# A change to a kernel

A Trainium2 kernel in Tile. Each change is traced through the code before it is run; then its result is given, and at the end why.

## The inputs

From the reference program:

~~~python
D_MODEL = 1024
BATCH = 1
SEQ = 512
DEPTH = 1
D_PLE = 256
M_HEADS = 4
M_QK = 128
M_V = 256
M_WIDTH = M_HEADS * M_V
M_CHUNK = 64
CONV_W = 4
A_HEADS = 8
A_DH = 64
A_WIDTH = A_HEADS * A_DH
IDX_HEADS = 8
IDX_DH = 64
TOPK_MAX = 256
Q_BLOCK = 128
REL_BUCKETS = 32
REL_MAX_DIST = 128
D_MIX = M_WIDTH + A_WIDTH
EPS = 1e-6
PROJ_SIZES = [
    M_HEADS * M_QK,
    M_HEADS * M_QK,
    M_WIDTH,
    M_WIDTH,
    M_WIDTH,
    2 * M_HEADS,
    A_WIDTH,
    A_WIDTH,
    A_WIDTH,
    A_WIDTH,
    IDX_HEADS * IDX_DH,
    IDX_DH,
    IDX_HEADS,
]
PROJ_TOTAL = int(sum(PROJ_SIZES))
SPLIT_POINTS = [int(v) for v in np.cumsum(PROJ_SIZES)[:-1]]
kernel_name = "hybrid_mlstm_dsa_parallel_heads"
_drawn_inputs = setup_inputs
def setup_inputs(seed: int = 0) -> dict:
    key = jax.random.key(seed)
    ks = jax.random.split(key, 16)
    f32 = jnp.float32
    x = jax.random.normal(ks[0], (BATCH, SEQ, D_MODEL), f32)
    p = jax.random.normal(ks[1], (DEPTH, BATCH, SEQ, D_PLE), f32)
    w_in = jax.random.normal(ks[2], (DEPTH, D_MODEL, PROJ_TOTAL), f32) * D_MODEL ** -0.5
    i_bias = 0.1 * jax.random.normal(ks[3], (DEPTH, M_HEADS), f32)
    f_bias = jnp.linspace(3.0, 6.0, M_HEADS, dtype=f32)[None] + 0.1 * jax.random.normal(ks[4], (DEPTH, M_HEADS), f32)
    b_gate = jnp.concatenate([i_bias, f_bias], axis=-1)
    conv_w = jax.random.normal(ks[5], (DEPTH, CONV_W, 2 * M_HEADS * M_QK), f32) * CONV_W ** -0.5
    w_out = jax.random.normal(ks[6], (DEPTH, D_MIX, D_MODEL), f32) * D_MIX ** -0.5
    norm_in = 1.0 + 0.1 * jax.random.normal(ks[7], (DEPTH, D_MODEL), f32)
    m_norm = 1.0 + 0.1 * jax.random.normal(ks[8], (DEPTH, M_WIDTH), f32)
    rel_bias = 0.5 * jax.random.normal(ks[9], (REL_BUCKETS, A_HEADS), f32)
    w_ple = jax.random.normal(ks[10], (DEPTH, D_PLE, D_MODEL), f32) * D_PLE ** -0.5
    w_ple_gate = jax.random.normal(ks[11], (DEPTH, D_MODEL, D_MODEL), f32) * D_MODEL ** -0.5
    norm_final = 1.0 + 0.1 * jax.random.normal(ks[12], (D_MODEL,), f32)
    return {"x": x, "p": p, "w_in": w_in, "b_gate": b_gate, "conv_w": conv_w, "w_out": w_out,
            "norm_in": norm_in, "m_norm": m_norm, "rel_bias": rel_bias, "w_ple": w_ple,
            "w_ple_gate": w_ple_gate, "norm_final": norm_final}
def setup_inputs(seed=0):
    import zlib
    import numpy as np
    out = dict(_drawn_inputs(seed))
    spreads = {}
    factors = {}
    for name, (base, spread) in spreads.items():
        noise = np.random.default_rng([zlib.crc32(name.encode()), seed]).standard_normal(out[name].shape)
        drawn = base * np.exp(spread * noise) if base else spread * noise
        out[name] = __import__('jax').numpy.asarray(drawn.astype(out[name].dtype))
    for name, factor in factors.items():
        out[name] = (out[name] * factor).astype(out[name].dtype)
    return out
~~~

## The kernel

This version passes the check below. Parts that the changes do not touch are left out, as marked.

~~~python
import heapq
import math
from contextlib import ExitStack
from itertools import chain
import numpy as np
import concourse.bass as bass
import concourse.tile as tile
from concourse import mybir
from concourse.masks import make_identity
from concourse._compat import with_exitstack
F32 = mybir.dt.float32
F32R = mybir.dt.float32r
AF = mybir.ActivationFunctionType
OP = mybir.AluOpType
PSUM = bass.MemoryType.PSUM
DRAM = bass.MemoryType.DRAM
P = 128
S = 512
D = 1024
NT = S // P
KT = D // P
MH, MQK, MV = 4, 128, 256
AH, DH = 8, 64
IH, IDH = 8, 64
TOPK = min(256, S // 4)
BUCKETS, MAXDIST = 32, 128
DPLE = 256
EPS = 1e-6
NTMP, NKEEP = 8, 37
COST_SC, COST_CV, COST_TK, COST_MX, RATE_M, RATE_A = 1.7, 2.0, 3.0, 2.0, 4.0, 2.8
NR, NW, ND, NS = 3, 4, 4, 1
QK0 = 10
POOLW = (0, 1, 2)
LAG1, LAG2, SW = 2, 1, 1664
BIG = 1e30
C_MQ, C_MK, C_MV, C_MO, C_MZ = 0, 512, 1024, 2048, 3072
C_IF = 4096
C_AQ, C_AK, C_AV, C_AZ = 4104, 4616, 5128, 5640
C_IQ, C_IK, C_IW = 6152, 6664, 6728
@with_exitstack
def block_kernel(ctx: ExitStack, tc: tile.TileContext, x, p, w_in, b_gate, conv_w, w_out, norm_in,
                 m_norm, rel_bias, w_ple, w_ple_gate, norm_final, buckets, out):
    nc = tc.nc
    V, A, G, T = nc.vector, nc.scalar, nc.gpsimd, nc.tensor
    def pool(name, bufs=1, space=None):
        kw = {} if space is None else {"space": space}
        return ctx.enter_context(tc.tile_pool(name=name, bufs=bufs, **kw))
    cp = pool("const")
    wp = pool("weights")
    sp = pool("slots")
    dp = pool("scratch", space=DRAM)
    pp = pool("psum", space=PSUM)
    def urgent():
        return tc.high_priority(offset=4000)
    def slot(tag, bufs, dtype=F32, shape=(P, S), name=None):
        return sp.tile(list(shape), dtype, tag=tag, bufs=bufs, name=name or tag)
    def tmp(name, dtype=F32, shape=(P, S)):
        return slot("t", NTMP, dtype, shape, name)
    def keep(name, dtype=F32, shape=(P, S)):
        return slot("L", NKEEP, dtype, shape, name)
    def mm_bank(name):
        return pp.tile([P, S], F32, tag="mm", bufs=4, name=name)
    def x_bank(name, shape=(P, S)):
        return pp.tile(list(shape), F32, tag="x", bufs=4, name=name)
    def col(name, n=1, bufs=1):
        return cp.tile([P, n], F32, tag=name, bufs=bufs, name=name)
    def f(ap):
        return ap.bitcast(F32)
# ... lines 69 to 73 left out
    vrows = cp.tile([48, P], F32, name="vrows")
# ... lines 75 to 78 left out
    ident = cp.tile([P, P], F32, name="ident")
# ... lines 80 to 82 left out
    vcols = cp.tile([P, 56], F32, name="vcols")
    def g_in(kt):
        return vcols[:, kt:kt + 1]
    def g_m4(c):
        return vcols[:, 48 + c:49 + c]
    def cw(j, c):
        return vcols[:, 16 + 8 * j + c:17 + 8 * j + c]
    uH = sp.tile([P, KT, S], F32R, tag="uH", bufs=1, name="uH")
    uL = sp.tile([P, KT, S], F32R, tag="uL", bufs=1, name="uL")
    ss = cp.tile([P, NT, 4], F32, name="ss")
    KP = 2
    plan, loaded, ready, count = [], {}, {}, [0, 0, 0]
    def slab(src, k0, nk, cols):
        plan.append(([src[k0 * P:(k0 + nk) * P, c:c + m] for c, m in cols], nk))
    def load(k):
        srcs, nk = plan[k]
        n = sum(src.shape[1] for src in srcs)
        raw = wp.tile([P, KP * S], F32, tag="raw", bufs=NR, name="raw")[:, 0:nk * n].rearrange("p (k n) -> p k n", n=n)
        o = 0
        for src in srcs:
            m = src.shape[1]
            nc.sync.dma_start(raw[:, :, o:o + m], src.rearrange("(k p) c -> p k c", p=P))
            o += m
        loaded[k] = raw
    def split(k):
        raw = loaded.pop(k)
        nk, n = raw.shape[1:]
        h = wp.tile([P, KP * S], F32R, tag="wh", bufs=NW, name="wh")[:, 0:nk * n].rearrange("p (k n) -> p k n", n=n)
        l = wp.tile([P, KP * S], F32R, tag="wl", bufs=NW, name="wl")[:, 0:nk * n].rearrange("p (k n) -> p k n", n=n)
        A.activation(h, raw, AF.Copy)
        V.tensor_tensor(l, raw, f(h), OP.subtract)
        ready[k] = h, l
    def feed(k):
        while count[0] < min(k + ND + 1, len(plan)):
            while count[1] <= count[0] - NR:
                split(count[1])
                count[1] += 1
            load(count[0])
            count[0] += 1
        while count[1] < min(k + NS + 1, len(plan)):
            split(count[1])
            count[1] += 1
    def piece():
        k = count[2]
        feed(k)
        count[2] += 1
        return ready.pop(k)
    back, credit, clock, due = [], [0.0], [0], []
    def later(n, fn, *args):
        heapq.heappush(due, (clock[0] + n, len(order), fn, args))
        order.append(None)
    order = []
    def tick():
        clock[0] += 1
        while due and due[0][0] <= clock[0]:
            _, _, fn, args = heapq.heappop(due)
            fn(*args)
        credit[0] += 1.0
        while back and credit[0] >= 0.0:
            g = back[0]
            cost = next(g, None)
            if cost is None:
                back.remove(g)
            else:
                credit[0] -= cost
        if not back:
            credit[0] = 0.0
    def pair(b):
        return [(C_AQ + P * b, P), (C_AK + P * b, P)]
    for cols in ([(C_IQ, S)], [(C_MQ, S)], [(C_MK, S)], [(C_MV, S)], [(C_MV + S, S)], [(C_MO, S)], [(C_MZ, S)],
                 [(C_MO + S, S)], [(C_MZ + S, S)], [(C_AV, S)], pair(0), pair(1), pair(2), [(C_AZ, S)], pair(3)):
        nk = KP * S // sum(m for _, m in cols)
        for k0 in range(0, KT, nk):
            slab(w_in[0], k0, nk, cols)
    for c in range(2):
        for k0 in range(0, 12, KP):
            slab(w_out[0], k0, KP, [(c * S, S)])
    for c in range(2):
        slab(w_ple[0], 0, 2, [(c * S, S)])
        for k0 in range(0, KT, KP):
            slab(w_ple_gate[0], k0, KP, [(c * S, S)])
    def dense_fm(nb, evac, tok0=0, name="fm"):
        nt = S - tok0
        banks = [mm_bank(f"{name}{b}") for b in range(nb)]
        k0 = 0
        while k0 < KT:
            h, l = piece()
            nk = h.shape[1]
            for b in range(nb):
                bs = slice(b * P, (b + 1) * P)
                for k in range(nk):
                    kt = k0 + k
                    T.matmul(banks[b][:, 0:nt], h[:, k, bs], uH[:, kt, tok0:], start=(kt == 0), stop=False)
                    T.matmul(banks[b][:, 0:nt], h[:, k, bs], uL[:, kt, tok0:], start=False, stop=False)
                    T.matmul(banks[b][:, 0:nt], l[:, k, bs], uH[:, kt, tok0:], start=False, stop=(kt == KT - 1))
                    if kt == KT - 1:
                        evac(b, banks[b])
                    tick()
                    yield
            k0 += nk
    def dense_tm(aH, aL, kts, evac, name="tm"):
        banks = [mm_bank(f"{name}{i}") for i in range(NT)]
        for k0 in range(0, len(kts), KP):
            sub = kts[k0:k0 + KP]
            h, l = piece()
            for i in range(NT):
                for k, kt in enumerate(sub):
                    first = k0 + k == 0
                    last = k0 + k == len(kts) - 1
                    T.matmul(banks[i], aH(kt, i), h[:, k, :], start=first, stop=False)
                    T.matmul(banks[i], aH(kt, i), l[:, k, :], start=False, stop=False)
                    T.matmul(banks[i], aL(kt, i), h[:, k, :], start=False, stop=last)
                    if last:
                        evac(i, banks[i])
                    tick()
                    yield
    def run(*gens):
        for g in gens:
            for _ in g:
                pass
    def weave(main, fill, rate):
        due = 0.0
        for k, _ in enumerate(main):
            due += rate(k)
            while due >= 1.0:
                due -= 1.0
                next(fill, None)
        run(fill)
    def u_h(kt, i):
        return uH[:, kt, i * P:(i + 1) * P]
    def u_l(kt, i):
        return uL[:, kt, i * P:(i + 1) * P]
    gb = cp.tile([P, 2], F32, name="gb")
# ... lines 216 to 218 left out
    NM = 108
    wv = w_in[0].rearrange("(k p) c -> p k c", p=P)
    qi, iqp, iqw, xt = {}, {}, {}, {}
    def evac_iq(b, ps):
        n = S - P
        for s in range(2):
            h = 2 * b + s
            t = qi[h] = keep(f"qi{h}", F32R, (P, n))
            me, other = slice(64 * s, 64 * s + 64), slice(64 - 64 * s, 128 - 64 * s)
            with urgent():
                A.activation(t[me, :], ps[me, 0:n], AF.Copy, scale=IDH ** -0.5)
                V.scalar_tensor_tensor(t[other, :], ps[me, 0:n], IDH ** -0.5, f(t[me, :]),
                                       op0=OP.mult, op1=OP.subtract)
    def iq_step(b, kt):
        h, l = iqw[kt // KP]
        k, bs, n = kt % KP, slice(b * P, (b + 1) * P), S - P
        if b not in iqp:
            iqp[b] = mm_bank(f"iq{b}")
        T.matmul(iqp[b][:, 0:n], h[:, k, bs], uH[:, kt, P:], start=(kt == 0), stop=False)
        T.matmul(iqp[b][:, 0:n], l[:, k, bs], uH[:, kt, P:], start=False, stop=False)
        T.matmul(iqp[b][:, 0:n], h[:, k, bs], uL[:, kt, P:], start=False, stop=(kt == KT - 1))
    def misc_step(kt):
        T.matmul(mps[0:NM, :], mh[:, kt, :], uH[:, kt, :], start=(kt == 0), stop=False)
        T.matmul(mps[0:NM, :], ml[:, kt, :], uH[:, kt, :], start=False, stop=False)
        T.matmul(mps[0:NM, :], mh[:, kt, :], uL[:, kt, :], start=False, stop=(kt == KT - 1))
    def turn(kt, i):
        T.transpose(xt[kt][:, i * P:(i + 1) * P], xs[i][kt // 4][:, (kt % 4) * P:(kt % 4 + 1) * P], ident)
    def spread(i):
        T.transpose(rps[:, i * P:(i + 1) * P], ss[:, i, 3:4].to_broadcast([P, P]), ident)
    def weights(kt):
        q, k = kt // KP, kt % KP
        if k == 0:
            iqw[q] = [wp.tile([P, KP, S], F32R, tag=t, bufs=NW, name=t) for t in ("wh", "wl")]
        h, l = iqw[q]
        A.activation(h[:, k, :], loaded[q][:, k, :], AF.Copy)
        (G if kt in POOLW else V).tensor_tensor(l[:, k, :], loaded[q][:, k, :], f(h)[:, k, :], OP.subtract)
    us = {}
    def scaled(kt):
        us[kt] = tmp("u")
        V.scalar_tensor_tensor(us[kt], xt[kt], g_in(kt), rB, op0=OP.mult, op1=OP.mult)
    def high(kt):
        A.activation(uH[:, kt, :], us[kt], AF.Copy)
    def low(kt):
        V.tensor_tensor(uL[:, kt, :], us.pop(kt), f(uH[:, kt, :]), OP.subtract)
    load(0)
    load(1)
    EN = mybir.EngineType
    with tc.manual_schedule(engines={EN.PE, EN.DVE, EN.Activation, EN.Pool}):
        for kt in range(4):
# ... lines 268 to 298 left out
        for kt in range(KT):
# ... lines 300 to 308 left out
            if kt == 0:
                mraw = wp.tile([P, KT, 80], F32, tag="raw", bufs=NR, name="mraw")
# ... lines 311 to 316 left out
            if kt == 3:
                mh = wp.tile([P, KT, NM], F32R, tag="wh", bufs=NW, name="mh")
                ml = wp.tile([P, KT, NM], F32R, tag="wl", bufs=NW, name="ml")
                G.memset(f(mh)[:, :, 76:104], 0.0)
                G.memset(f(ml)[:, :, 76:104], 0.0)
                for a, b, n in ((0, 0, 76), (104, 76, 4)):
                    A.activation(mh[:, :, a:a + n], mraw[:, :, b:b + n], AF.Copy)
                    G.tensor_tensor(ml[:, :, a:a + n], mraw[:, :, b:b + n], f(mh)[:, :, a:a + n], OP.subtract)
            for b in range(min(kt + 1, 4)):
                for k in range(kt if b < kt or kt >= 4 else 0, kt + 1):
                    iq_step(b, k)
            if kt == 2:
# ... lines 329 to 335 left out
            if kt == 6:
                for q in range(4):
                    loaded.pop(q)
                count[:] = [4, 4, 4]
                feed(3)
        misc_step(6)
        misc_step(7)
    ctx.enter_context(tc.manual_schedule(engines={EN.PE, EN.DVE, EN.Activation, EN.Pool}))
    for b in range(4):
        evac_iq(b, iqp[b])
    k1 = keep("ik1", F32R)
    k2 = keep("ik2", F32R)
    rw = [keep(f"rows{r}") for r in range(4)]
    with urgent():
        for o in (0, 64):
            A.activation(k1[o:o + 64, :], mps[0:64, :], AF.Copy)
            V.tensor_tensor(k2[o:o + 64, :], mps[0:64, :], f(k1[0:64, :]), OP.subtract)
        A.activation(rw[0][64:76, :], mps[64:76, :], AF.Identity, bias=gb[64:76, 0:1], scale=gb[64:76, 1:2])
        A.activation(rw[0][96:108, :], mps[96:108, :], AF.Identity, bias=gb[96:108, 0:1])
    iwt = cp.tile([P, NT, 12], F32, name="iwt")
    rb = cp.tile([BUCKETS, AH], F32, name="rb")
    nc.sync.dma_start(rb, rel_bias)
    oh = tmp("oh", shape=(BUCKETS, S))
    nc.sync.dma_start(oh, buckets)
    tv = sp.tile([P, SW], F32, tag="sH", bufs=1, name="tv")[0:AH, 0:S]
    V.memset(tv[:, 256:S], BIG)
    tdram = dp.tile([AH, P, S], F32, name="tdram")
    def prepare():
        yield 4.0
        iw_ps = x_bank("iw_ps")
        for i in range(1, NT):
            T.transpose(iw_ps[:, i * 12:(i + 1) * 12], rw[0][64:76, i * P:(i + 1) * P], ident[64:76, 64:76])
        yield 1.0
        V.tensor_copy(iwt[:, 1:, :], iw_ps[:, 12:48].rearrange("p (i c) -> p i c", c=12))
        tv_ps = x_bank("tv_ps")
        T.matmul(tv_ps[0:AH, :], rb, oh, start=True, stop=True)
        yield 2.0
        V.tensor_copy(tv[:, 0:256], tv_ps[0:AH, 0:256])
        yield 2.0
        nc.scalar.dma_start(tdram[:, :, 0:384],
                            tv[:, 0:384].rearrange("h (o c) -> h o c", o=1).to_broadcast([AH, P, 384]))
    def load_bias():
        t = sp.tile([P, AH, 2 * P], F32, tag="tz", bufs=1, name="tz")
        nc.scalar.dma_start(t, bass.AP(tensor=tdram.tensor, offset=tdram.offset + P - 1,
                                     ap=[[S - 1, P], [P * S, AH], [1, 2 * P]]))
        return t
    mqk = {}
    def conv(c, raw):
        y = mqk[c]
        for j in range(1, 4):
            V.scalar_tensor_tensor(y[:, j:], raw[:, 0:S - j], cw(3 - j, c), y[:, j:], op0=OP.mult, op1=OP.add)
            yield COST_CV
        A.activation(raw, y, AF.Tanh, scale=0.5)
        yield COST_CV
        V.scalar_tensor_tensor(y, raw, 1.0, y, op0=OP.add, op1=OP.mult)
        yield 1.0
    def evac_qk(c0):
        def go(b, ps):
            c = c0 + b
            y = mqk[c] = keep(f"mqk{c}")
            raw = keep(f"raw{c}")
            A.activation(raw, ps, AF.Copy)
            A.activation(y, ps, AF.Copy, scale=cw(3, c))
            back.insert(len(back) - 1, conv(c, raw))
        return go
# ... lines 401 to 404 left out
    OFF = [0, 512, 896, 1152]
    adram = dp.tile([MH, 1280], F32, name="adram")
    def sequences():
        A.activation(fr[1], fr[0], AF.Abs)
        A.activation(fr[2], fr[1], AF.Exp, scale=-1.0)
        yield 3.0
        A.activation(fr[1], fr[2], AF.Ln, bias=1.0)
        yield 3.0
        V.scalar_tensor_tensor(lr[2], fr[0], 0.0, fr[1], op0=OP.min, op1=OP.subtract)
        yield 1.0
        V.tensor_tensor_scan(lr[1], lr[2], lr[0], 0.0, op0=OP.add, op1=OP.max)
        yield 2.0
        arow = sp.tile([P, SW], F32, tag="sL", bufs=1, name="arow")
# ... lines 418 to 429 left out
        def summed(sc, r, i, h):
            w = iwt[:, i, h:h + 1]
            if h == 0:
                V.tensor_scalar(sc, r, w, None, op0=OP.mult)
            else:
                V.scalar_tensor_tensor(sc, r, w, sc, op0=OP.mult, op1=OP.add)
        def causal(sc, i):
            G.affine_select(out=sc[:, i * P:], in_=sc[:, i * P:], compare_op=OP.is_ge, fill=-1e38, base=0,
                            pattern=[[-1, P]], channel_multiplier=1)
# ... lines 439 to 451 left out
    def topk():
        for r in range(TOPK // 8):
            for i in range(1, NT):
                m8 = col(f"m8_{i}", 8, bufs=2)
                V.max(out=m8, in_=sel[i])
                V.match_replace(out=sel[i], in_to_replace=m8, in_values=sel[i], imm_value=-3e38)
                yield COST_TK
        for i in range(1, NT):
            V.tensor_scalar(sel[i], sel[i], -2e38, BIG, op0=OP.is_gt, op1=OP.mult)
            yield 1.0
        ended[0] = True
    back += [prepare(), scores(), sequences(), topk()]
    run(dense_fm(4, evac_qk(0), name="mq"), dense_fm(4, evac_qk(4), name="mk"))
    vH, vL = {}, {}
    def evac_mv(c):
        def go(i, ps):
            for d, dd in ((0, vH), (1, vL)):
                dd[i, c] = keep(f"v{d}_{i}_{c}", F32R, (P, 2, MV + 2))
            src = ps.rearrange("p (h v) -> p h v", h=2)
            G.memset(f(vH[i, c])[:, :, MV:], 1.0)
            G.memset(f(vL[i, c])[:, :, MV:], 0.0)
            A.activation(vH[i, c][:, :, 0:MV], src, AF.Copy)
            later(1, V.tensor_tensor, vL[i, c][:, :, 0:MV], src, f(vH[i, c])[:, :, 0:MV], OP.subtract)
        return go
    for c in range(2):
        run(dense_tm(u_h, u_l, list(range(KT)), evac_mv(c), name="mv"))
    gcol = cp.tile([P, 2, NT, MH], F32, name="gcol")
# ... lines 479 to 495 left out
    def evac_o(b0):
        def ev(b, ps):
            go[b0 + b] = keep(f"go{b0 + b}")
            A.activation(go[b0 + b], ps, AF.Tanh, scale=0.5)
        return ev
    def evac_z(b0):
        def ev(b, ps):
            sz = tmp("sz")
            g = go[b0 + b]
            A.activation(sz, ps, AF.Tanh, scale=0.5)
            later(1, V.scalar_tensor_tensor, sz, sz, 1.0, ps, OP.add, OP.mult)
            later(2, V.scalar_tensor_tensor, g, g, 1.0, sz, OP.add, OP.mult)
        return ev
    def gates_oz(c):
        yield from dense_fm(4, evac_o(4 * c), name="o")
        yield from dense_fm(4, evac_z(4 * c), name="z")
    mixH, mixL = {}, {}
    def split_mix(h):
        for c in (2 * h, 2 * h + 1):
            mixH[c], mixL[c] = keep(f"mixH{c}", F32R), keep(f"mixL{c}", F32R)
            A.activation(mixH[c], go[c], AF.Copy)
            yield COST_MX
            V.tensor_tensor(mixL[c], go[c], f(mixH[c]), OP.subtract)
            yield COST_MX
    qkH, qkL = {}, {}
    def split_qk(h):
        for c in (h, 4 + h):
            y = mqk.pop(c)
            qkH[c], qkL[c] = keep(f"qkH{c}", F32R), keep(f"qkL{c}", F32R)
            A.activation(qkH[c], y, AF.Copy)
            later(2, V.tensor_tensor, qkL[c], y, f(qkH[c]), OP.subtract)
    ex, sHL = {}, {}
    def decays_load(h, j):
        n = S - j * P
        e = ex[h, j] = tmp("e", shape=(P, n))
        nc.scalar.dma_start(e, bass.AP(tensor=adram.tensor, offset=adram.offset + h * 1280 + OFF[j],
                                       ap=[[0, P], [1, n]]))
    def decays(h, j):
        e = ex[h, j]
        G.affine_select(out=e[:, 0:P], in_=e[:, 0:P], compare_op=OP.is_ge, fill=-BIG, base=0,
                        pattern=[[1, P]], channel_multiplier=-1)
        later(2, A.activation, e, e, AF.Exp, gcol[:, 0, j, h:h + 1])
    def state_scores(h, j):
        if j == 0:
            sHL[h] = [sp.tile([P, SW], F32R, tag=t, bufs=1, name=t) for t in ("sH", "sL")]
# ... lines 541 to 544 left out
        ps = x_bank("st_ps", (P, n))
# ... lines 546 to 552 left out
    def numerators(h, i):
        sH, sL = sHL[h]
        c = h // 2
        ps = x_bank("nm_ps", (P, MV + 2))
        for j in range(i + 1):
            o = OFF[j] + (i - j) * P
            aH, aL = sH[:, o:o + P], sL[:, o:o + P]
            bH, bL = vH[j, c][:, h % 2, :], vL[j, c][:, h % 2, :]
            T.matmul(ps, aH, bH, start=(j == 0), stop=False)
            T.matmul(ps, aH, bL, start=False, stop=False)
            T.matmul(ps, aL, bH, start=False, stop=(j == i))
        st = col("st", 4, bufs=4)
        hm = tmp("hm", shape=(P, MV))
        def squares():
            A.activation(st[:, 0:1], ps[:, MV:MV + 1], AF.Square, scale=EPS ** 0.5)
            A.activation(hm, ps[:, 0:MV], AF.Square, scale=MV ** -0.5, accum_out=st[:, 1:2])
        def factor():
            V.scalar_tensor_tensor(st[:, 2:3], st[:, 0:1], gcol[:, 1, i, h:h + 1], st[:, 1:2], op0=OP.max, op1=OP.add)
            G.tensor_tensor(st[:, 3:4], st[:, 2:3], neghalf[:, 0:1], OP.pow)
        def turned():
            hp = x_bank("hp_ps", (P, MV))
            for q in range(2):
                T.transpose(hp[:, q * P:(q + 1) * P], hm[:, q * P:(q + 1) * P], ident)
            later(1, gate, hp)
        def gate(hp):
            for q in range(2):
                g = go[2 * h + q][:, i * P:(i + 1) * P]
                V.scalar_tensor_tensor(g, hp[:, q * P:(q + 1) * P], g_m4(2 * h + q), g, op0=OP.mult, op1=OP.mult)
            if i == NT - 1:
                back.insert(0, split_mix(h))
        later(1, squares)
        later(2, factor)
        later(4, A.activation, hm, ps[:, 0:MV], AF.Copy, 0.0, st[:, 3:4])
        later(6, turned)
    def mlstm():
        steps = [(fn, h, k) for h in range(MH) for fn in (state_scores, numerators) for k in range(NT)]
        for k, (fn, h, i) in enumerate(steps):
            fn(h, i)
            for ahead, prep in ((1, decays), (2, decays_load)):
                if k + ahead < len(steps) and steps[k + ahead][0] is state_scores:
                    later(1, prep, *steps[k + ahead][1:])
            if fn is numerators and i == 0 and h < MH - 1:
                later(2, split_qk, h + 1)
            yield
    az = {}
    def evac_az(b, ps):
        sg = tmp("sgz")
        az[b] = keep(f"az{b}")
        A.activation(sg, ps, AF.Tanh, scale=0.5)
        later(1, V.scalar_tensor_tensor, az[b], sg, 1.0, ps, OP.add, OP.mult)
    av = {}
    def evac_av(i, ps):
        t = av[i] = sp.tile([P, AH, 2 * DH], F32R, tag="av", bufs=NT, name=f"av{i}")
        src = ps.rearrange("p (h d) -> p h d", h=AH)
        A.activation(t[:, :, 0:DH], src, AF.Copy)
        later(1, V.tensor_tensor, t[:, :, DH:], src, f(t)[:, :, 0:DH], OP.subtract)
    aq, ak1, ak2 = {}, {}, {}
    def evac_aqk(pair):
        def go(b, ps):
            for s in range(2):
                me, other = slice(64 * s, 64 * s + 64), slice(64 - 64 * s, 128 - 64 * s)
                h = 2 * pair + s
                if b == 0:
                    t = aq[h] = keep(f"aq{h}", F32R)
                    A.activation(t[me, :], ps[me, :], AF.Copy, scale=-DH ** -0.5)
                    later(1, V.scalar_tensor_tensor, t[other, :], ps[me, :], -DH ** -0.5, f(t[me, :]), OP.mult, OP.subtract)
                else:
                    t1, t2 = ak1[h], ak2[h] = keep(f"ak1_{h}", F32R), keep(f"ak2_{h}", F32R)
                    for o in (me, other):
                        A.activation(t1[o, :], ps[me, :], AF.Copy)
                    for o in (me, other):
                        later(2, V.tensor_tensor, t2[o, :], ps[me, :], f(t1[me, :]), OP.subtract)
        return go
    def attention():
        units = [(h, i) for h in range(AH) for i in range(NT)]
        prob, pt, ha = {}, {}, {}
        def masks(h, i):
            n = (i + 1) * P
            t = prob[h, i] = tmp("pr", shape=(P, n))
            if i > 1:
                G.tensor_scalar(t[:, 0:n - 256], sel[i][:, 0:n - 256], tz[:, h, 0:1], None, op0=OP.add)
            if i > 0:
                V.tensor_tensor(t[:, n - 256:], sel[i][:, n - 256:], tz[:, h, :], OP.add)
        def logits(h, i):
            n = (i + 1) * P
            ps = x_bank("lg_ps", (P, n))
            lhs = aq[h][:, i * P:n]
            T.matmul(ps, lhs, ak1[h][:, 0:n], start=True, stop=False)
            T.matmul(ps, lhs, ak2[h][:, 0:n], start=False, stop=True)
            sm = col("sm", 4, bufs=6)
            t = prob[h, i]
            def least():
                V.tensor_tensor_reduce(t, ps, tz[:, h, P:] if i == 0 else t, 1.0, 3e38, OP.add, OP.min, sm[:, 0:1])
            def norm():
                V.reciprocal(sm[:, 2:3], sm[:, 1:2])
                if i % 2 == 0:
                    V.tensor_scalar(t, t, sm[:, 2:3], None, op0=OP.mult)
            later(1, least)
            later(2, lambda: A.activation(t, t, AF.Exp, bias=sm[:, 0:1], scale=-1.0, accum_out=sm[:, 1:2]))
            later(3, norm)
            if i % 2:
                later(4, A.activation, t, t, AF.Copy, 0.0, sm[:, 2:3])
        def turned(t, i):
            return bass.AP(tensor=t.tensor, offset=t.offset + P * i, ap=[list(t.ap[0]), [3 * P, i + 1], [1, P]])
        def flip(h, i):
            if i == 0:
                pt[h] = [sp.tile([P, SW], F32R, tag=n, bufs=1, name=n) for n in ("sH", "sL")]
            tH, tL = pt[h]
            pr = prob.pop((h, i))
            ps = x_bank("pt_ps", (P, i + 1, P))
            for j in range(i + 1):
                T.transpose(ps[:, j, :], pr[:, j * P:(j + 1) * P], ident)
            later(1, A.activation, turned(tH, i), ps, AF.Copy)
            later(2, V.tensor_tensor, turned(tL, i), ps, f(turned(tH, i)), OP.subtract)
        def values(h):
            tH, tL = pt.pop(h)
            op = x_bank("av_ps")
            for j in range(NT):
                w, js = av[j][:, h, :], slice(4 * P * j, 4 * P * j + S - j * P)
                T.matmul(op[:, j * P:], w, tH[:, js], start=(j == 0), stop=False)
                T.matmul(op[:, j * P:], w, tL[:, js], start=False, stop=(j == NT - 1))
            b, s = h // 2, h % 2
            if s == 0:
                ha[b] = keep(f"ha{b}")
            lo = tmp("lo", shape=(DH, S))
            later(1, A.activation, lo, op[DH:, :], AF.Copy)
            later(2, V.tensor_tensor, ha[b][s * DH:(s + 1) * DH, :], op[0:DH, :], lo, OP.add)
        def close(b):
            c = 8 + b
            mixH[c] = keep(f"mixH{c}", F32R)
            mixL[c] = keep(f"mixL{c}", F32R)
            V.scalar_tensor_tensor(az[b], ha.pop(b), 0.5, az[b], op0=OP.mult, op1=OP.mult)
            later(1, A.activation, mixH[c], az[b], AF.Copy)
            later(2, V.tensor_tensor, mixL[c], az[b], f(mixH[c]), OP.subtract)
        n = len(units)
        masks(*units[0])
        for k in range(n + LAG1 + LAG2):
            if k < n:
                logits(*units[k])
            if k + 1 < n:
                later(1, masks, *units[k + 1])
            q = k - LAG1 - LAG2
            if q >= 0 and q % NT == NT - 1:
                values(q // NT)
                if q // NT % 2:
                    later(4 if q // NT > 1 else 26, close, q // NT // 2)
            if 0 <= k - LAG1 < n:
                flip(*units[k - LAG1])
            yield
    def attention_in(b):
        return dense_fm(2, evac_aqk(b), name="aqk")
    hs, xr = {}, {}
    def evac_out(c):
        def ev(i, ps):
            t = hs[i, c] = keep(f"h{i}_{c}")
            V.tensor_tensor(t, ps, xr[c][:, i, :], OP.add)
            if c:
                later(2, turn_h, c, i, mm_bank("hT_ps").rearrange("p (k t) -> p k t", t=P))
        return ev
    def project(c):
        yield from dense_tm(lambda kt, i: mixH[kt][:, i * P:(i + 1) * P], lambda kt, i: mixL[kt][:, i * P:(i + 1) * P],
                            list(range(12)), evac_out(c), name="wo")
    def load_residual(c):
        t = xr[c] = sp.tile([P, NT, S], F32, tag="tz", bufs=1, name=f"xr{c}")
        nc.sync.dma_start(t, x[0, :, c * S:(c + 1) * S].rearrange("(i p) c -> p i c", p=P))
# ... lines 718 to 723 left out
            decays_load(0, 1)
        if k == QK0 + 18:
            decays(0, 0)
    weave(mlstm(), chain(gates_oz(1), dense_tm(u_h, u_l, list(range(KT)), evac_av, name="av"), attention_in(0),
                         attention_in(1)), lambda k: RATE_M)
    while not ended[0]:
        tick()
    out0 = project(0)
    weave(attention(), chain(attention_in(2), dense_fm(4, evac_az, name="az"), attention_in(3),
                             (next(out0) for _ in range(40))), lambda k: RATE_A)
    load_residual(0)
    plt = sp.tile([P, SW], F32, tag="sH", bufs=1, name="plt")
# ... lines 736 to 738 left out
    hH = sp.tile([P, KT, S], F32R, tag="uH", bufs=1, name="hH")
    hL = sp.tile([P, KT, S], F32R, tag="uL", bufs=1, name="hL")
    pH, pL = {}, {}
    def turn_h(c, i, ps):
        for k in range(4):
            T.transpose(ps[:, k, :], hs[i, c][:, k * P:(k + 1) * P], ident)
        dst = (slice(None), slice(4 * c, 4 * c + 4), slice(i * P, (i + 1) * P))
        later(1, A.activation, hH[dst], ps, AF.Copy)
        later(2, V.tensor_tensor, hL[dst], ps, f(hH[dst]), OP.subtract)
    def turns():
        for i in range(NT):
            turn_h(0, i, x_bank("hT_ps", (P, 4, P)))
            yield 4.0
        for k in range(2):
            ps = x_bank(f"ppt{k}")
            for i in range(NT):
                T.transpose(ps[:, i * P:(i + 1) * P], pl[:, i, k * P:(k + 1) * P], ident)
            pH[k], pL[k] = keep(f"pH{k}", F32R), keep(f"pL{k}", F32R)
            later(1, A.activation, pH[k], ps, AF.Copy)
            later(2, V.tensor_tensor, pL[k], ps, f(pH[k]), OP.subtract)
            yield 4.0
    ple = {}
    def ple_product(c):
        h, l = piece()
        for i in range(NT):
            ps = ple[i, c] = x_bank(f"ple{i}_{c}")
            for k in range(2):
                ts = slice(i * P, (i + 1) * P)
                T.matmul(ps, pH[k][:, ts], h[:, k, :], start=(k == 0), stop=False)
                T.matmul(ps, pH[k][:, ts], l[:, k, :], start=False, stop=False)
                T.matmul(ps, pL[k][:, ts], h[:, k, :], start=False, stop=(k == 1))
                tick()
# ... lines 771 to 773 left out
    gf = sp.tile([P, SW], F32, tag="sL", bufs=1, name="gf")
# ... lines 775 to 777 left out
    def gated(i, c, ps, o, n, acc, wait):
        sg = tmp("sgg", shape=(P, n))
        t = hs[i, c][:, o:o + n]
        A.activation(sg, ps[:, o:o + n], AF.Tanh, scale=0.5)
        def add():
            V.scalar_tensor_tensor(sg, sg, 1.0, ple[i, c][:, o:o + n], op0=OP.add, op1=OP.mult)
            V.scalar_tensor_tensor(t, sg, 0.5, t, op0=OP.mult, op1=OP.add)
            if wait:
                later(2, square)
            else:
                square()
        def square():
            A.activation(sg, t, AF.Square, scale=D ** -0.5, accum_out=acc)
# ... lines 791 to 794 left out
    def evac_gate0(i, ps):
        gated(i, 0, ps, 0, S, fs[i][:, 0:1], True)
        later(4, V.tensor_tensor, hs[i, 0], hs[i, 0], gfin[0], OP.mult)
    def evac_gate1(i, parts):
        r = fs[i][:, 3:4]
        for q, ps in enumerate(parts):
            gated(i, 1, ps, q * 256, 256, fs[i][:, 1 + q:2 + q], False)
            if q == 0:
                V.tensor_scalar(r, fs[i][:, 1:2], fs[i][:, 0:1], EPS, op0=OP.add, op1=OP.add)
            yield
        V.tensor_tensor(r, r, fs[i][:, 2:3], OP.add)
        G.tensor_tensor(r, r, neghalf[:, 0:1], OP.pow)
        V.tensor_tensor(hs[i, 1], hs[i, 1], gfin[1], OP.mult)
        for q in range(2):
            cs = slice(q * 256, (q + 1) * 256)
            V.tensor_scalar(hs[i, 1][:, cs], hs[i, 1][:, cs], r, None, op0=OP.mult)
            A.activation(hs[i, 0][:, cs], hs[i, 0][:, cs], AF.Copy, scale=r)
            if i == NT - 1:
                nc.sync.dma_start(out[0, i * P:(i + 1) * P, S + q * 256:S + (q + 1) * 256], hs[i, 1][:, cs])
        if i < NT - 1:
            nc.sync.dma_start(out[0, i * P:(i + 1) * P, S:], hs[i, 1])
        nc.scalar.dma_start(out[0, i * P:(i + 1) * P, 0:S], hs[i, 0])
        yield
    def h_h(kt, i):
        return hH[:, kt, i * P:(i + 1) * P]
    def h_l(kt, i):
        return hL[:, kt, i * P:(i + 1) * P]
    ple_product(0)
    run(dense_tm(h_h, h_l, list(range(KT)), evac_gate0, name="wg"))
    ple_product(1)
    wg = [piece() for k in range(0, KT, KP)]
    for i in range(NT):
        parts = [mm_bank(f"wg{i}_{q}") for q in range(2 if i == NT - 1 else 1)]
        w = S // len(parts)
        done = evac_gate1(i, [parts[0], parts[-1]])
        for q, ps in enumerate(parts):
            cs = slice(q * w, (q + 1) * w)
            for kt in range(KT):
                h, l = wg[kt // KP]
                T.matmul(ps[:, cs], h_h(kt, i), h[:, kt % KP, cs], start=(kt == 0), stop=False)
                T.matmul(ps[:, cs], h_h(kt, i), l[:, kt % KP, cs], start=False, stop=False)
                T.matmul(ps[:, cs], h_l(kt, i), h[:, kt % KP, cs], start=False, stop=(kt == KT - 1))
                tick()
            next(done)
        run(done)
def _bucket_table():
    t = np.zeros((BUCKETS, S), np.float32)
    exact = BUCKETS // 2
    for c in range(256):
        d = 255 - c
        b = d
        if d >= exact:
            v = np.log(np.float32(d) / np.float32(exact)) / np.float32(math.log(MAXDIST / exact))
            b = min(exact + int(np.float32(v) * np.float32(BUCKETS - exact)), BUCKETS - 1)
        t[b, c] = -1.0
    return t
_INS = ["x", "p", "w_in", "b_gate", "conv_w", "w_out", "norm_in", "m_norm", "rel_bias", "w_ple",
        "w_ple_gate", "norm_final"]
def kernel(**inputs):
# ... lines 854 to 856 left out
    arrays, args = {}, []
    named = [(n, np.ascontiguousarray(inputs[n])) for n in _INS] + [("buckets", _bucket_table())]
    for name, a in named:
        arrays[f"in_{name}_dram"] = a
        args.append(nc.dram_tensor(f"in_{name}_dram", a.shape, mybir.dt.from_np(a.dtype), kind="ExternalInput").ap())
    args.append(nc.dram_tensor("out_0_dram", (1, S, D), F32, kind="ExternalOutput").ap())
# ... lines 863 to 867 left out
~~~

## The check

Each version is built for the chip and then run in the instruction-level simulator with its race detector on. The run must end, and the outputs must be finite and agree with the reference within bounds. A version can fail by a data race, a semaphore race, a deadlock, NaN or inf, wrong values, a read of memory that it has not written, or a refusal by the build. The simulator fills memory that was never written with NaN and refuses most reads of bytes that still belong to an earlier tile. Tile gives a tile its slot at its first write; tiles of one tag take their slots in the order in which the code first writes them, while other ready work may be reordered; a deadlock over slots is found when the kernel is built.

## Change 1, to the kernel above

~~~diff
--- before.py
+++ after.py
@@ -26,12 +26,12 @@
 BUCKETS, MAXDIST = 32, 128
 DPLE = 256
 EPS = 1e-6
-NTMP, NKEEP = 8, 37
+NTMP, NHM, NKEEP = 7, 3, 37
 COST_SC, COST_CV, COST_TK, COST_MX, RATE_M, RATE_A = 1.7, 2.0, 3.0, 2.0, 4.0, 2.8
-NR, NW, ND, NS = 3, 4, 4, 1
+NR, NW, NS = 3, 4, 1
 QK0 = 10
 POOLW = (0, 1, 2)
-LAG1, LAG2, SW = 2, 1, 1664
+SW = 1664
 BIG = 1e30
 C_MQ, C_MK, C_MV, C_MO, C_MZ = 0, 512, 1024, 2048, 3072
 C_IF = 4096
@@ -109,19 +109,23 @@
         nk, n = raw.shape[1:]
         h = wp.tile([P, KP * S], F32R, tag="wh", bufs=NW, name="wh")[:, 0:nk * n].rearrange("p (k n) -> p k n", n=n)
         l = wp.tile([P, KP * S], F32R, tag="wl", bufs=NW, name="wl")[:, 0:nk * n].rearrange("p (k n) -> p k n", n=n)
-        A.activation(h, raw, AF.Copy)
-        V.tensor_tensor(l, raw, f(h), OP.subtract)
         ready[k] = h, l
-    def feed(k):
-        while count[0] < min(k + ND + 1, len(plan)):
-            while count[1] <= count[0] - NR:
-                split(count[1])
-                count[1] += 1
+        halves = [slice(0, nk // 2), slice(nk // 2, nk)]
+        jobs.extend((k, A.activation, (h[:, q, :], raw[:, q, :], AF.Copy)) for q in halves)
+        jobs.extend((k, V.tensor_tensor, (l[:, q, :], raw[:, q, :], f(h)[:, q, :], OP.subtract)) for q in halves)
+    jobs = []
+    def work():
+        k, fn, args = jobs.pop(0)
+        fn(*args)
+        if (not jobs or jobs[0][0] != k) and count[0] < len(plan):
             load(count[0])
             count[0] += 1
+    def feed(k):
         while count[1] < min(k + NS + 1, len(plan)):
             split(count[1])
             count[1] += 1
+        while jobs and jobs[0][0] <= k:
+            work()
     def piece():
         k = count[2]
         feed(k)
@@ -137,6 +141,8 @@
         while due and due[0][0] <= clock[0]:
             _, _, fn, args = heapq.heappop(due)
             fn(*args)
+        if jobs:
+            work()
         credit[0] += 1.0
         while back and credit[0] >= 0.0:
             g = back[0]
@@ -150,7 +156,7 @@
     def pair(b):
         return [(C_AQ + P * b, P), (C_AK + P * b, P)]
     for cols in ([(C_IQ, S)], [(C_MQ, S)], [(C_MK, S)], [(C_MV, S)], [(C_MV + S, S)], [(C_MO, S)], [(C_MZ, S)],
-                 [(C_MO + S, S)], [(C_MZ + S, S)], [(C_AV, S)], pair(0), pair(1), pair(2), [(C_AZ, S)], pair(3)):
+                 [(C_MO + S, S)], [(C_MZ + S, S)], [(C_AV, S)], pair(0), pair(1), pair(2), pair(3), [(C_AZ, S)]):
         nk = KP * S // sum(m for _, m in cols)
         for k0 in range(0, KT, nk):
             slab(w_in[0], k0, nk, cols)
@@ -221,14 +227,14 @@
     qi, iqp, iqw, xt = {}, {}, {}, {}
     def evac_iq(b, ps):
         n = S - P
+        half = [slice(0, 64), slice(64, 128)]
         for s in range(2):
-            h = 2 * b + s
-            t = qi[h] = keep(f"qi{h}", F32R, (P, n))
-            me, other = slice(64 * s, 64 * s + 64), slice(64 - 64 * s, 128 - 64 * s)
-            with urgent():
-                A.activation(t[me, :], ps[me, 0:n], AF.Copy, scale=IDH ** -0.5)
-                V.scalar_tensor_tensor(t[other, :], ps[me, 0:n], IDH ** -0.5, f(t[me, :]),
-                                       op0=OP.mult, op1=OP.subtract)
+            t = qi[2 * b + s] = keep(f"qi{2 * b + s}", F32R, (P, n))
+            A.activation(t[half[s], :], ps[half[s], 0:n], AF.Copy, scale=IDH ** -0.5)
+        for s in range(2):
+            t = qi[2 * b + s]
+            V.scalar_tensor_tensor(t[half[1 - s], :], ps[half[s], 0:n], IDH ** -0.5, f(t[half[s], :]),
+                                   op0=OP.mult, op1=OP.subtract)
     def iq_step(b, kt):
         h, l = iqw[kt // KP]
         k, bs, n = kt % KP, slice(b * P, (b + 1) * P), S - P
@@ -322,6 +328,8 @@
                 for a, b, n in ((0, 0, 76), (104, 76, 4)):
                     A.activation(mh[:, :, a:a + n], mraw[:, :, b:b + n], AF.Copy)
                     G.tensor_tensor(ml[:, :, a:a + n], mraw[:, :, b:b + n], f(mh)[:, :, a:a + n], OP.subtract)
+            if kt == 7:
+                feed(5)
             for b in range(min(kt + 1, 4)):
                 for k in range(kt if b < kt or kt >= 4 else 0, kt + 1):
                     iq_step(b, k)
@@ -336,8 +344,9 @@
             if kt == 6:
                 for q in range(4):
                     loaded.pop(q)
-                count[:] = [4, 4, 4]
-                feed(3)
+                for q in range(4, 4 + NR):
+                    load(q)
+                count[:] = [4 + NR, 4, 4]
         misc_step(6)
         misc_step(7)
     ctx.enter_context(tc.manual_schedule(engines={EN.PE, EN.DVE, EN.Activation, EN.Pool}))
@@ -346,12 +355,12 @@
     k1 = keep("ik1", F32R)
     k2 = keep("ik2", F32R)
     rw = [keep(f"rows{r}") for r in range(4)]
-    with urgent():
-        for o in (0, 64):
-            A.activation(k1[o:o + 64, :], mps[0:64, :], AF.Copy)
-            V.tensor_tensor(k2[o:o + 64, :], mps[0:64, :], f(k1[0:64, :]), OP.subtract)
-        A.activation(rw[0][64:76, :], mps[64:76, :], AF.Identity, bias=gb[64:76, 0:1], scale=gb[64:76, 1:2])
-        A.activation(rw[0][96:108, :], mps[96:108, :], AF.Identity, bias=gb[96:108, 0:1])
+    for o in (0, 64):
+        A.activation(k1[o:o + 64, :], mps[0:64, :], AF.Copy)
+    A.activation(rw[0][64:76, :], mps[64:76, :], AF.Identity, bias=gb[64:76, 0:1], scale=gb[64:76, 1:2])
+    A.activation(rw[0][96:108, :], mps[96:108, :], AF.Identity, bias=gb[96:108, 0:1])
+    for o in (0, 64):
+        V.tensor_tensor(k2[o:o + 64, :], mps[0:64, :], f(k1[0:64, :]), OP.subtract)
     iwt = cp.tile([P, NT, 12], F32, name="iwt")
     rb = cp.tile([BUCKETS, AH], F32, name="rb")
     nc.sync.dma_start(rb, rel_bias)
@@ -361,7 +370,7 @@
     V.memset(tv[:, 256:S], BIG)
     tdram = dp.tile([AH, P, S], F32, name="tdram")
     def prepare():
-        yield 4.0
+        yield 10.0
         iw_ps = x_bank("iw_ps")
         for i in range(1, NT):
             T.transpose(iw_ps[:, i * 12:(i + 1) * 12], rw[0][64:76, i * P:(i + 1) * P], ident[64:76, 64:76])
@@ -454,8 +463,9 @@
             for i in range(1, NT):
                 m8 = col(f"m8_{i}", 8, bufs=2)
                 V.max(out=m8, in_=sel[i])
+                yield COST_TK / 2
                 V.match_replace(out=sel[i], in_to_replace=m8, in_values=sel[i], imm_value=-3e38)
-                yield COST_TK
+                yield COST_TK / 2
         for i in range(1, NT):
             V.tensor_scalar(sel[i], sel[i], -2e38, BIG, op0=OP.is_gt, op1=OP.mult)
             yield 1.0
@@ -562,7 +572,7 @@
             T.matmul(ps, aH, bL, start=False, stop=False)
             T.matmul(ps, aL, bH, start=False, stop=(j == i))
         st = col("st", 4, bufs=4)
-        hm = tmp("hm", shape=(P, MV))
+        hm = sp.tile([P, MV], F32, tag="hm", bufs=NHM, name="hm")
         def squares():
             A.activation(st[:, 0:1], ps[:, MV:MV + 1], AF.Square, scale=EPS ** 0.5)
             A.activation(hm, ps[:, 0:MV], AF.Square, scale=MV ** -0.5, accum_out=st[:, 1:2])
@@ -583,7 +593,7 @@
         later(1, squares)
         later(2, factor)
         later(4, A.activation, hm, ps[:, 0:MV], AF.Copy, 0.0, st[:, 3:4])
-        later(6, turned)
+        later(8, turned)
     def mlstm():
         steps = [(fn, h, k) for h in range(MH) for fn in (state_scores, numerators) for k in range(NT)]
         for k, (fn, h, i) in enumerate(steps):
@@ -596,10 +606,9 @@
             yield
     az = {}
     def evac_az(b, ps):
-        sg = tmp("sgz")
         az[b] = keep(f"az{b}")
-        A.activation(sg, ps, AF.Tanh, scale=0.5)
-        later(1, V.scalar_tensor_tensor, az[b], sg, 1.0, ps, OP.add, OP.mult)
+        A.activation(az[b], ps, AF.Tanh, scale=0.5)
+        later(1, V.scalar_tensor_tensor, az[b], az[b], 1.0, ps, OP.add, OP.mult)
     av = {}
     def evac_av(i, ps):
         t = av[i] = sp.tile([P, AH, 2 * DH], F32R, tag="av", bufs=NT, name=f"av{i}")
@@ -609,19 +618,19 @@
     aq, ak1, ak2 = {}, {}, {}
     def evac_aqk(pair):
         def go(b, ps):
+            half = [slice(0, 64), slice(64, 128)]
             for s in range(2):
-                me, other = slice(64 * s, 64 * s + 64), slice(64 - 64 * s, 128 - 64 * s)
-                h = 2 * pair + s
+                h, me, other = 2 * pair + s, half[s], half[1 - s]
                 if b == 0:
                     t = aq[h] = keep(f"aq{h}", F32R)
-                    A.activation(t[me, :], ps[me, :], AF.Copy, scale=-DH ** -0.5)
-                    later(1, V.scalar_tensor_tensor, t[other, :], ps[me, :], -DH ** -0.5, f(t[me, :]), OP.mult, OP.subtract)
+                    later(s, A.activation, t[me, :], ps[me, :], AF.Copy, 0.0, -DH ** -0.5)
+                    later(s + 2, V.scalar_tensor_tensor, t[other, :], ps[me, :], -DH ** -0.5, f(t[me, :]),
+                          OP.mult, OP.subtract)
                 else:
                     t1, t2 = ak1[h], ak2[h] = keep(f"ak1_{h}", F32R), keep(f"ak2_{h}", F32R)
-                    for o in (me, other):
-                        A.activation(t1[o, :], ps[me, :], AF.Copy)
-                    for o in (me, other):
-                        later(2, V.tensor_tensor, t2[o, :], ps[me, :], f(t1[me, :]), OP.subtract)
+                    for q, o in enumerate((me, other)):
+                        later(2 * s + q, A.activation, t1[o, :], ps[me, :], AF.Copy)
+                        later(2 * s + q + 2, V.tensor_tensor, t2[o, :], ps[me, :], f(t1[me, :]), OP.subtract)
         return go
     def attention():
         units = [(h, i) for h in range(AH) for i in range(NT)]
@@ -685,19 +694,24 @@
             later(1, A.activation, mixH[c], az[b], AF.Copy)
             later(2, V.tensor_tensor, mixL[c], az[b], f(mixH[c]), OP.subtract)
         n = len(units)
+        turns_at, values_at = {}, {}
+        for k, (h, i) in enumerate(units):
+            turns_at.setdefault(k + (4 if i == 0 else 3), []).append((h, i))
+        for h in range(AH):
+            values_at[NT * h + 8] = h
         masks(*units[0])
-        for k in range(n + LAG1 + LAG2):
+        for k in range(NT * AH + 5):
             if k < n:
                 logits(*units[k])
             if k + 1 < n:
                 later(1, masks, *units[k + 1])
-            q = k - LAG1 - LAG2
-            if q >= 0 and q % NT == NT - 1:
-                values(q // NT)
-                if q // NT % 2:
-                    later(4 if q // NT > 1 else 26, close, q // NT // 2)
-            if 0 <= k - LAG1 < n:
-                flip(*units[k - LAG1])
+            if k in values_at:
+                h = values_at[k]
+                values(h)
+                if h % 2:
+                    later(4 if h > 3 else 40 if h == 1 else 10, close, h // 2)
+            for h, i in turns_at.get(k, ()):
+                flip(h, i)
             yield
     def attention_in(b):
         return dense_fm(2, evac_aqk(b), name="aqk")
@@ -729,7 +743,7 @@
     while not ended[0]:
         tick()
     out0 = project(0)
-    weave(attention(), chain(attention_in(2), dense_fm(4, evac_az, name="az"), attention_in(3),
+    weave(attention(), chain(attention_in(2), attention_in(3), dense_fm(4, evac_az, name="az"),
                              (next(out0) for _ in range(40))), lambda k: RATE_A)
     load_residual(0)
     plt = sp.tile([P, SW], F32, tag="sH", bufs=1, name="plt")
@@ -822,19 +836,35 @@
     ple_product(0)
     run(dense_tm(h_h, h_l, list(range(KT)), evac_gate0, name="wg"))
     ple_product(1)
-    wg = [piece() for k in range(0, KT, KP)]
-    for i in range(NT):
+    wg = []
+    def gate_step(i, ps, cs, kt):
+        if kt // KP == len(wg):
+            wg.append(piece())
+        h, l = wg[kt // KP]
+        T.matmul(ps[:, cs], h_h(kt, i), h[:, kt % KP, cs], start=(kt == 0), stop=False)
+        T.matmul(ps[:, cs], h_h(kt, i), l[:, kt % KP, cs], start=False, stop=False)
+        T.matmul(ps[:, cs], h_l(kt, i), h[:, kt % KP, cs], start=False, stop=(kt == KT - 1))
+        tick()
+    def finish(done, q):
+        next(done)
+        if q:
+            run(done)
+    two = [mm_bank(f"wg{i}") for i in range(2)]
+    for k0 in range(0, KT, KP):
+        for i in range(2):
+            for k in range(KP):
+                gate_step(i, two[i], slice(0, S), k0 + k)
+    for i in range(2):
+        done = evac_gate1(i, [two[i], two[i]])
+        later(2 + 2 * i, finish, done, 0)
+        later(3 + 2 * i, finish, done, 1)
+    for i in range(2, NT):
         parts = [mm_bank(f"wg{i}_{q}") for q in range(2 if i == NT - 1 else 1)]
         w = S // len(parts)
         done = evac_gate1(i, [parts[0], parts[-1]])
         for q, ps in enumerate(parts):
-            cs = slice(q * w, (q + 1) * w)
             for kt in range(KT):
-                h, l = wg[kt // KP]
-                T.matmul(ps[:, cs], h_h(kt, i), h[:, kt % KP, cs], start=(kt == 0), stop=False)
-                T.matmul(ps[:, cs], h_h(kt, i), l[:, kt % KP, cs], start=False, stop=False)
-                T.matmul(ps[:, cs], h_l(kt, i), h[:, kt % KP, cs], start=False, stop=(kt == KT - 1))
-                tick()
+                gate_step(i, ps, slice(q * w, (q + 1) * w), kt)
             next(done)
         run(done)
 def _bucket_table():
~~~

### Trace

1. The diff, hunk by hunk.
   - Constants: NTMP goes 8→7, tag "hm" gets NHM=3, and ND, LAG1 and LAG2 go.
   - `split` queues half-slab jobs; `work` runs one per tick and loads the next slab into "raw". "wh" and "wl" keep 4 slots.
   - Plan: pair(3) moves before C_AZ.
   - `evac_iq`: regrouped.
   - kt==7: gains `feed(5)`.
   - kt==6: loads slabs 4..6.
   - k1/k2: regrouped.
   - `prepare`: yields 10.
   - `topk`: yields between its two instructions.
   - `hm`: own tag, `turned` at +8.
   - `evac_az`: in place.
   - `evac_aqk`: staggered.
   - `attention`: flips 3 or 4 steps late, values at 4h+8, 37 steps, new `close` delays.
   - Fill order: aqk 2, aqk 3, az, 40 items of out0.
   - Final gate: pieces taken lazily, banks 0 and 1 interleaved, `finish` deferred.

2. Is a slab always loaded before it is split? After kt==6, count is [7,4,4]. `feed(5)` splits 4, 5 and 6, all loaded; its jobs up to 5 run and load 7 and 8. At piece k, slabs through k-1 are finished, so count[0] ≥ k+3, and split(k+1) finds its entry. Within a slab both copies precede both subtractions, and `feed` drains jobs ≤ k before `ready.pop(k)`. This holds to the end of the plan.

3. Do the "wh" slots suffice at `feed(5)`? In first-write order they are iqw0, iqw1, iqw2, mh, iqw3, slab 4, slab 5 (`weights` partly unseen in its calls). Slab 4 and slab 5 need two of iqw0..iqw2 beyond the one iqw3 took. Those serve kt 0..5, and their iq_step reads precede kt==7 in PE order. mh may stay live through misc_step(7). The slots suffice.

4. `hm`: numerators come every 4 ticks in `mlstm`; a tile is first written at +1 and transposed at +8. Tile j+3 is written at 12+1=13, after the transposes of tile j at 8. Three slots hold, and the old four-column `st` ring is likewise long enough.

5. `evac_aqk`: the latest read is 2·1+1+2=5 ticks after the b=1 evacuation. For aqk 3 that evacuation is in item 32 at clock 31, so its last read is at tick 36. The az bank 3 first matmul is in item 39. Banks are free in program order. The positional call `AF.Copy, 0.0, -DH ** -0.5` matches the order in `AF.Copy, 0.0, st[:, 3:4]`, so bias is 0 and scale is right.

6. `flip` and the shared sH/sL: at k=4h+8, `values(h)` is issued before flip(h+1,0), whose writes come by `later`. Unit 4h+3 flips at 4h+6, two steps earlier, so its copies and subtractions are emitted. In "t", at most units k-4..k plus `lo` live, that is 6 of 7, and masks(k+1) follows the flips that free up to two. No cycle there.

7. `later` only fires inside `tick`, and in this weave ticks come only from fill items. The items number 16+16+32+40=104. The main side has NT*AH+5=37 steps at 2.8, so 103 items run inside the loop and one in `run(fill)`. Before body k there have been floor(2.8k) ticks, sometimes one fewer at multiples of 5.

8. Does `az` exist before each `close`? With k0 in twos, az evacuates at items 58, 60, 62 and 64. close(0): k=12, 33 ticks, +40 = 73. close(1): k=20, 55 or 56 ticks, +10 = 65 or 66, after item 60. close(2): k=28, 78 ticks, +4 = 82. All find their tile.

9. Are the mix tiles ready for `project(0)`? Its items 33..40 take kt 8 and 9 and are fill items 97..104. mixH/mixL 8 and 9 are written by ticks 75 and 68. Those close.

10. kt 10 and 11 remain: items 41..48 of out0, after the weave. mixH/mixL 10 are written by tick 84. For 11: `values_at[NT * h + 8] = h` puts values(7) at k=36, the last step. Ticks before it: floor(100.8)=100. `later(4 if h > 3 ...)` makes close(3) due at 104. Tick 104 is the last fill item's, so `close(3)` runs there, at the very end of the weave. Inside it, `later(1, A.activation, mixH[c], ...)` is due at 105 and `later(2, V.tensor_tensor, mixL[c], ...)` at 106.

11. The rest of out0, run by hand. Item 41: i=0, kt=10, matmuls, then `tick()` to 105, which emits the mixH[11] copy. Item 42: i=0, kt=11. The lines are `T.matmul(banks[i], aH(kt, i), h...)`, the same with l, then `T.matmul(banks[i], aL(kt, i), h[:, k, :], start=False, stop=last)`, where aL is `mixL[kt]`. Only afterwards does item 42 tick to 106 and emit the mixL[11] subtraction. So the first 128 columns of mixL[11] are read before any instruction in the trace has written that tile.

12. Could something order it otherwise? The keys exist, since `close` assigns both tiles at 104, so there is no Python error. Tile tracks a read against earlier writes; here there is none, so the later subtraction becomes a write after the read. In the old code values(7) came at k=34, 95 ticks, +4 = 99, and mixL[11] was emitted at 101, inside the 104. Now the chain is 5 ticks later and two steps longer.

13. Could ticks intervene between the weave and item 41? The printed lines there are `load_residual(0)`, the `plt` tile, the hH/hL tiles and definitions; none ticks. The lines left out after `plt` and before `gf` would have to tick twice first. `turns` cannot precede all of it usefully, since `turn_h(0, i, ...)` reads hs[i, 0], which out0's final items produce.

14. Remaining places, briefly. The gate tail: `finish` is due within 5 ticks, inside the 8 ticks of i=2; the fifth mm bank of the group, wg3_1, reuses wg0's after its evacuation. `gate_step` takes each piece once at i=0, and four "wh" slots hold the four slabs. `evac_az` in place has one PSUM input. `topk` keeps max before match_replace on one engine. These close.

15. Weighing: the mixL[11] read at clock 105 against its write at 106 is fixed by program order on every schedule, unless unseen lines tick. The expected result is a read of bytes not yet written for that tile, met before any output is compared; a refusal by the build over the same read is the nearest alternative.

Verdict before the run: it reads memory that it has not written, or goes out of bounds (chance of passing: 21 in 100).

### Result

The version read memory that it had not written, or went out of bounds.

~~~text
RuntimeError: Attempt to read data for sbuf tensor mixL11_4058 (id: 583) accessed memory that's potentially conflicting with
  - aq6_3246 (line 56, id: 474)
~~~

## Trying a fix

Step 11 found this: mixL11 in the message is the tile that item 42 reads at clock 105 and close(3) fills at 106; aq6, id 474, is the slot's earlier tile. The repair must emit both mix tiles sooner without preceding the last `ha[3]` addition at 102; shortening the late delay suffices.

~~~diff
--- before.py
+++ after.py
@@ -710,5 +710,5 @@
                 values(h)
                 if h % 2:
-                    later(4 if h > 3 else 40 if h == 1 else 10, close, h // 2)
+                    later(2 if h > 3 else 40 if h == 1 else 10, close, h // 2)
             for h, i in turns_at.get(k, ()):
                 flip(h, i)
~~~

values(7) queues the `ha[3]` addition for tick 102 before it queues close(3), so the heap runs the addition first at that tick. The mixH[11] copy follows at 103 and the mixL[11] subtraction at 104, before items 41 and 42. close(2) moves to 80, behind its own addition and az[2]. The slot order is otherwise unchanged: only `mixL[11]` is now first written before `hs[0, 0]`. The main risk is a second fault in the gate tail or in the left-out lines. Chance of passing: 84 in 100.

The patched version passed the check.

The run confirms that `later(2 if h > 3 ...)` emits `mixL[11]` in time and that outputs agree; the patched version was not run on a chip. It cures the fault rather than quieting the check. Only `mixL[11]` had to come sooner, not both mix tiles as said before the run: the `mixH[11]` copy, emitted at 105, already preceded item 42. It gives up the two-tick gap between the last `ha` addition and `close`, for h=5 too, where nothing failed. A delay of 3 would do by count: item 41's tick reaches 105. That was not run.

## Why change 1 failed

Deciding rule, from the code: a `dense_tm` item issues its matmuls before its own `tick()`, so an operand queued with `later` must be emitted by the end of the previous item. Before the change nothing but tick counts protected these lines: the subtraction came out within the weave's fill items.

A chip would be harmed: the code emits the subtraction after the matmul, which would take old bytes for `mixL[11]`.

The trace in hindsight. The forecast before the first run was right, for the right cause; steps 10 and 11 decided it. One error is in step 13, which says the unseen lines "would have to tick twice first". One tick suffices: it reaches 105, item 41's reaches 106, and item 42 would then read a written tile. The failing result settles that doubt: no hidden tick saved the read. Step 3 leans on left-out calls of `weights`; the patched version passed, so no slot deadlock arose there.

To carry over. When a change delays a producer queued with `later`, count its emission tick against the last fill item and the consumer's exact item, since the consumer's matmul comes before that item's own tick.
